# A change to a kernel

A Trainium2 kernel in raw Bass. Each change is traced through the code before it is run; then its result is given, and at the end why.

## The inputs

From the reference program:

~~~python
D_MODEL = 1024
BATCH = 1
SEQ = 256
DEPTH = 2
DEC_BATCH = 8
DEC_SEQ = 8
PAST_LEN = 1024
PAGE_SIZE = 128
N_MIXERS = 2
N_GDN_LAYERS = (DEPTH + 1) // 2
N_NSA_LAYERS = DEPTH // 2
RMS_EPS = 1e-6
GDN_QK_HEADS = 8
GDN_V_HEADS = 16
GDN_DK = 128
GDN_DV = 128
GDN_QK_DIM = GDN_QK_HEADS * GDN_DK
GDN_V_DIM = GDN_V_HEADS * GDN_DV
GDN_CONV_CH = 2 * GDN_QK_DIM + GDN_V_DIM
GDN_CONV_W = 4
GDN_CHUNK = 64
GDN_PROJ = GDN_CONV_CH + GDN_V_DIM + 2 * GDN_V_HEADS
NSA_HEADS = 16
NSA_KV_GROUPS = 4
NSA_GROUP_SIZE = NSA_HEADS // NSA_KV_GROUPS
NSA_DH = 64
NSA_Q_DIM = NSA_HEADS * NSA_DH
NSA_KV_DIM = NSA_KV_GROUPS * NSA_DH
NSA_N_KV = 6
NSA_N_GATES = 3
NSA_PROJ = NSA_Q_DIM + NSA_N_KV * NSA_KV_DIM + NSA_N_GATES * NSA_HEADS
CMP_STRIDE = 16
CMP_LEN = 2 * CMP_STRIDE
CMP_HIDDEN = 256
SEL_BLOCK = 64
SEL_TOPN = 8
WINDOW = 512
NSA_Q_BLOCK = 64
NEG_INF = -1e30
FORCE_SCORE = 1e9
D_FF = 2816
FFN_CONV_W = 3
kernel_name = "hybrid_gdn_nsa_convffn_step"
~~~

The reference program's inputs, by name, type and shape:

~~~text
x_prompt: float32 [1, 256, 1024]
x_sample: float32 [8, 8, 1024]
cache_nsa_kv: float32 [1, 80, 128, 4, 4, 64]
cache_nsa_win: float32 [1, 8, 512, 2, 4, 64]
state_gdn_s: float32 [1, 8, 16, 128, 128]
state_gdn_conv: float32 [1, 8, 3, 4096]
state_ffn_conv: float32 [2, 8, 2, 2816]
page_table: int32 [8, 8]
gdn_norm: float32 [1, 1024]
gdn_w_in: float32 [1, 1024, 6176]
gdn_conv_w: float32 [1, 4, 4096]
gdn_a_log: float32 [1, 16]
gdn_dt_bias: float32 [1, 16]
gdn_out_norm: float32 [1, 128]
gdn_w_out: float32 [1, 2048, 1024]
nsa_norm: float32 [1, 1024]
nsa_w_in: float32 [1, 1024, 2608]
nsa_cmp_pe: float32 [1, 2, 32, 64]
nsa_cmp_w1: float32 [1, 2, 32, 64, 256]
nsa_cmp_w2: float32 [1, 2, 256, 64]
nsa_w_out: float32 [1, 1024, 1024]
ffn_norm: float32 [2, 1024]
ffn_w_up: float32 [2, 1024, 5632]
ffn_conv_w: float32 [2, 3, 2816]
ffn_w_down: float32 [2, 2816, 1024]
final_norm: float32 [1024]
~~~

## The kernel

This version passes the check below. Parts that the changes do not touch are left out, as marked.

~~~python
from contextlib import ExitStack
import numpy as np
import concourse.bass as bass
from concourse import mybir
ALU = mybir.AluOpType
ACT = mybir.ActivationFunctionType
F32 = mybir.dt.float32
F32R = mybir.dt.float32r
I32 = mybir.dt.int32
AX = mybir.AxisListType
P = 128
D = 1024
# ... lines 13 to 15 left out
T = TP + TS
EPS = 1e-6
QKH, VH, DK = 8, 16, 128
# ... lines 19 to 23 left out
FF = 2816
# ... lines 25 to 61 left out
def constants():
    parts, where, at = [], {}, 0
# ... lines 64 to 75 left out
    pad = lambda a: np.concatenate([a, np.zeros((P - a.shape[0], a.shape[1]))])
# ... lines 77 to 84 left out
    low = [((t[:, None] >> k) % 2 == 1) & ((t[None, :] >> k) == (t[:, None] >> k) - 1) for k in range(7)]
# ... lines 86 to 135 left out
        self.sem, self.order, self.at, self.first = sem, order, 0, len(order) if lag else 1 if loop else 0
        self.index = {name: n for n, name in enumerate(order)}
        assert len(self.index) == len(order)
    def step(self, name):
        assert self.order[self.at] == name, (name, self.order[self.at])
        self.at = (self.at + 1) % len(self.order)
        return 1
    def count(self, name, it=0):
        return it * len(self.order) + self.index[name] + 1 + self.first
    def all_before(self, it, extra=0):
        return it * len(self.order) + extra + self.first
class Space:
    def __init__(self, low, high, cut, size):
        self.low, self.high, self.cut, self.size, self.at = low, high, cut, size, 0
    def take(self, *dims, parts=P, off=None):
        n = int(np.prod(dims))
        if off is None:
            off = self.at
            self.at += n
        assert off + n <= self.size and (off >= self.cut or off + n <= self.cut), (off, n)
        ap = self.high[0:parts, off - self.cut:off - self.cut + n] if off >= self.cut else self.low[0:parts, off:off + n]
        return shaped(ap, dims)
# ... lines 158 to 164 left out
def build(nc, ins, outs, where, base_cols):
    ctx = ExitStack()
    with ctx:
        def sem(name):
            return ctx.enter_context(nc.semaphore(name))
        def steps(name, order, loop=False, lag=False):
            return Steps(sem(name), order, loop, lag)
# ... lines 172 to 177 left out
        space = Space(sbuf_low, sbuf_high, cut, size)
        def rounded(name, ap):
            at = ap.offset + (cut if ap.tensor.name == sbuf_high.name else 0)
            dims = ap.shape[1:]
            n = int(np.prod(dims))
            twin = nc.alloc_sbuf_tensor_at(name, [P, n], F32R, offset=sbuf_at + 4 * at, align_bytes=4)
            return shaped(twin[:, 0:n], dims)
        tables = space.take(base_cols)
        def const(name, parts=P):
            at, n = where[name]
            return tables[0:parts, at:at + n]
        ident, ones = const("ident"), const("ones")
# ... lines 190 to 241 left out
        space.at = phase
# ... lines 243 to 248 left out
        for tb, rows in ((0, P), (1, P), (2, TS)):
# ... lines 250 to 274 left out
        def pe_start(pe):
# ... lines 276 to 287 left out
            pe.matmul(psum[:, SUM_BANK, 0:T], ones, rinv, start=True, stop=True).then_inc(pe_steps.sem, pe_steps.step("sum"))
# ... lines 289 to 299 left out
        def copy_turn(eng, n):
            pitch, dst, items, rows = turns[n]
# ... lines 302 to 328 left out
        def dve_start(dve):
# ... lines 330 to 336 left out
            def add_squares(c):
                sq = hT[:, :, CHUNKS[c]]
                dve.wait_ge(act_steps.sem, act_steps.count(f"square{c}"))
                dve.tensor_tensor(sq[:, 0:4], sq[:, 0:4], sq[:, 4:8], ALU.add).then_inc(dve_steps.sem, dve_steps.step(f"half{c}"))
                dve.wait_ge(dve_steps.sem, dve_steps.count(f"half{c}"))
                dve.tensor_tensor(sq[:, 0:2], sq[:, 0:2], sq[:, 2:4], ALU.add).then_inc(dve_steps.sem, dve_steps.step(f"quarter{c}"))
                dve.wait_ge(dve_steps.sem, dve_steps.count(f"quarter{c}"))
                dve.tensor_tensor(rinv[:, CHUNKS[c]], sq[:, 0, :], sq[:, 1, :], ALU.add).then_inc(dve_steps.sem, dve_steps.step(f"tile{c}"))
# ... lines 345 to 356 left out
            for k in range(KD + 1):
# ... lines 358 to 360 left out
                if k:
                    dve.wait_ge(x_hi, SPLITS["gdn_in"][0] + k)
                    dve.scalar_tensor_tensor(out=g_low_rounded(k - 1), in0=g_low(k - 1), scalar=1.0, in1=hT_rounded[:, k - 1, :],
                                             op0=ALU.mult, op1=ALU.subtract).then_inc(x_lo, 1)
            low_part(dve, "gdn_in", 1, KD * 2)
        class NormAhead:
# ... lines 367 to 381 left out
            def add(self, dve, k):
# ... lines 383 to 385 left out
                dve.tensor_tensor(rinv, rinv, conv_y[k % 2][:, 0:T], ALU.add).then_inc(self.dve_steps.sem, self.dve_steps.step(f"added{k}"))
# ... lines 387 to 390 left out
            def dve_tile(self, dve, k):
                dve.wait_ge(x_hi, SPLITS[self.units][0] + k + 1)
                dve.scalar_tensor_tensor(out=self.low_rounded(k), in0=xT[:, k, :], scalar=self.weight(k), in1=hT_rounded[:, k, :],
                                         op0=ALU.mult, op1=ALU.subtract).then_inc(x_lo, 1)
                if k:
                    self.add(dve, k)
            def pe_sum(self, pe):
                pe.wait_ge(self.dve_steps.sem, self.dve_steps.count(f"added{KD - 1}"))
                pe.matmul(psum[:, SUM_BANK, 0:T], ones, rinv, start=True, stop=True).then_inc(self.pe_steps.sem, self.pe_steps.step("sum"))
# ... lines 400 to 472 left out
        def low_part(eng, name, u, kn):
# ... lines 474 to 477 left out
            eng.tensor_tensor(ring_lo[w % RING][:, 0:kn * P], sl, hi[:, 0:kn * P], ALU.subtract).then_inc(lo_done, 1)
# ... lines 479 to 494 left out
        def multiply_unit(pe, name, i, j, tile, high, low, kn, lanes=(0, 1), from_tile=None):
# ... lines 496 to 536 left out
        def later_taps(dve, taps_done, tag, xp, y, taps, hist):
            n_out = TP + NB * (hist + TQ)
            for n in range(1, hist + 1):
                if n > 1:
                    dve.wait_ge(taps_done.sem, taps_done.count(f"{tag}t{n - 1}"))
                dve.scalar_tensor_tensor(out=y[:, 0:n_out], in0=xp[:, n:n + n_out], scalar=taps(n), in1=y[:, 0:n_out],
                                         op0=ALU.mult, op1=ALU.add).then_inc(taps_done.sem, taps_done.step(f"{tag}t{n}"))
# ... lines 544 to 548 left out
        space.at = phase
        qkv = space.take(NCT, T)
        z = space.take(VH, T)
        core = space.at
# ... lines 553 to 555 left out
        S3 = dict(tap=steps("gdn_first_tap", [f"tap{j}" for j in range(NTILE)]),
                  silu=steps("gdn_silu", [f"silu{j}" for j in range(NTILE)]),
                  conv=steps("gdn_conv", [x for j in range(NTILE) for x in conv_steps(f"{j}", GP)]))
# ... lines 559 to 562 left out
        def pe_gdn_in(pe):
# ... lines 564 to 566 left out
            with pe.Fori(0, NQ) as i:
                for j in range(4):
# ... lines 569 to 572 left out
                    for x in (2 * j, 2 * j + 1):
                        last = pe.transpose(psum[0:27, 4 + x // 4, (x % 4) * P:(x % 4 + 1) * P], tails[:, x, :], ident)
# ... lines 575 to 624 left out
        def pool_gdn_in(pool):
            pool.wait_ge(S1["act"].sem, S1["act"].count("g8"))
            pool.wait_ge(ab_split, 1)
            pool.tensor_tensor(w_ab_lo, w_ab, w_ab_hi, ALU.subtract).then_inc(ab_split, 1)
# ... lines 629 to 636 left out
        def dve_gdn_in(dve):
            for j in range(NCT):
                u, l = j // 2, j % 2
                dve.wait_ge(S3["tap"].sem, S3["tap"].count(f"tap{j}"))
                later_taps(dve, S3["conv"], f"{j}", xpg[l], conv_y[l], lambda n: gconv[:, j, NB * GP + n:NB * GP + n + 1], GP)
                if l == 0:
                    low_part(dve, "gdn_in", u + 2, KD * 2)
            for u in range(NCT // 2 + 2, 24):
# ... lines 645 to 660 stand in the diff
            act.wait_ge(ab_done, 1)
            act.wait_ge(small_in, 16 * 4)
            act.activation(gx[0], psum[0:VH, 7, 0:T], ACT.Exp, scale=-1.0).then_inc(act_steps.sem, act_steps.step("nbexp"))
            def squares(g):
                if g >= 2:
                    act.wait_ge(S4["pe"].sem, S4["pe"].count(f"sum{g - 2}"))
                act.activation(sq[g % 2], qkv[:, 4 * g:4 * g + 4, :], ACT.Square).then_inc(act_steps.sem, act_steps.step(f"sq{g}"))
# ... lines 668 to 674 left out
            act.activation(inv_qk, psum[0:VH, 4, 0:T], ACT.Sqrt, bias=eps_col[0:VH, :]).then_inc(act_steps.sem, act_steps.step("root"))
            act.wait_ge(act_steps.sem, act_steps.count("expn"))
            act.activation(gx[2], gx[2], ACT.Ln, bias=1.0).then_inc(act_steps.sem, act_steps.step("log"))
            act.activation(ea, a_log, ACT.Exp).then_inc(act_steps.sem, act_steps.step("ea"))
            act.wait_ge(dve_steps.sem, dve_steps.count("gap"))
            act.activation(rows4[:, C_E, :], gx[3], ACT.Exp).then_inc(act_steps.sem, act_steps.step("egap"))
            act.activation(gx[1], rows4[:, C_G, :], ACT.Exp).then_inc(act_steps.sem, act_steps.step("eg"))
# ... lines 682 to 694 stand in the diff
                dve.wait_ge(S4["pe"].sem, S4["pe"].count(f"wide{j}"))
                dve.scalar_tensor_tensor(out=qkv[:, j, :], in0=psum[:, j % 4, 0:T], scalar=float(DK) ** -0.5 if j < QKH else 1.0,
                                         in1=qkv[:, j, :], op0=ALU.mult, op1=ALU.mult).then_inc(dve_steps.sem, dve_steps.step(f"out{j}"))
            dve.wait_ge(act_steps.sem, act_steps.count("root"))
            dve.reciprocal(inv_qk, inv_qk).then_inc(dve_steps.sem, dve_steps.step("inv"))
            for j in range(8):
                normed(j)
            dve.wait_ge(act_steps.sem, act_steps.count("ea"))
            dve.tensor_tensor(gx[3], gx[3], gx[2], ALU.add).then_inc(dve_steps.sem, dve_steps.step("soft"))
            dve.wait_ge(dve_steps.sem, dve_steps.count("soft"))
            dve.tensor_scalar(gx[3], gx[3], ea, -1.0, ALU.mult, ALU.mult).then_inc(dve_steps.sem, dve_steps.step("g"))
            dve.wait_ge(dve_steps.sem, dve_steps.count("g"))
            dve.tensor_tensor_scan(rows4[:, C_G, :], const("carry", VH), gx[3], 0.0, ALU.mult, ALU.add).then_inc(dve_steps.sem, dve_steps.step("scan"))
            dve.wait_ge(dve_steps.sem, dve_steps.count("scan"))
            g = rows4[:, C_G, :]
            dve.tensor_tensor(gx[3][:, 0:TP].rearrange("p (a b) -> p a b", a=2),
                                     g[:, P - 1:TP:P].unsqueeze(2).to_broadcast([VH, 2, P]),
                                     g[:, 0:TP].rearrange("p (a b) -> p a b", a=2), ALU.subtract).then_inc(dve_steps.sem, dve_steps.step("gap0"))
            dve.tensor_tensor(seqs(gx[3][:, TP:T]), g[:, TP + TQ - 1:T:TQ].unsqueeze(2).to_broadcast([VH, NB, TQ]),
                                     seqs(g[:, TP:T]), ALU.subtract).then_inc(dve_steps.sem, dve_steps.step("gap"))
            for j in range(8, 12):
                normed(j)
# ... lines 717 to 722 stand in the diff
            turned = psum[:, 5, 0:3 * 4 * VH].rearrange("p (u c h) -> p u c h", u=3, c=4)
            dve.tensor_copy(gtok[:, 0:2], turned[:, 0:2]).then_inc(dve_steps.sem, dve_steps.step("tok"))
            dve.tensor_copy(gtok[TS:P, 2, C_N, :], turned[TS:P, 2, C_N, :])
            dve.tensor_copy(gtok[0:TS, 2], turned[0:TS, 2]).then_inc(dve_steps.sem, dve_steps.step("toks"))
        def pe_gates(pe):
            act_steps, dve_steps = S4["act"], S4["dve"]
# ... lines 729 to 734 left out
            def spread(j):
                if j >= 4:
                    pe.wait_ge(dve_steps.sem, dve_steps.count(f"out{j - 4}"))
                pe.matmul(psum[:, j % 4, 0:T], ident[0:VH, j:j + 1].to_broadcast([VH, P]), inv_qk, start=True, stop=True).then_inc(
                    S4["pe"].sem, S4["pe"].step(f"wide{j}"))
            pe.wait_ge(dve_steps.sem, dve_steps.count("inv"))
# ... lines 741 to 745 left out
            pe.wait_ge(dve_steps.sem, dve_steps.count("nb"))
            for u, (c0, n) in enumerate(((0, P), (P, P), (TP, TS))):
                for c in range(4):
                    at = (u * 4 + c) * VH
                    pe.transpose(psum[0:n, 5, at:at + VH], rows4[:, c, c0:c0 + n], ident[0:VH, 0:VH])
            at = (2 * 4 + C_N) * VH
            pe.matmul(psum[TS:P, 5, at:at + VH], gx[1][:, TP:T], ident[0:VH, 0:VH], start=True, stop=True).then_inc(S4["pe"].sem, S4["pe"].step("turned"))
        space.at = scratch
        W3 = 3 * P
        kS = space.take(W3)
        qS = space.take(T)
        hd = []
        for _ in range(2):
            start = space.at
# ... lines 760 to 766 stand in the diff
        kqmask = kmask_space[:, 0:NB * 2 * 32].rearrange("p (e b x c) -> p e b x c", e=2, b=4, x=2)
        for h in hd:
# ... lines 769 to 776 stand in the diff
        pair_of = lambda at, n: space.take(2, head_size, off=scratch + W3 + T)[:, :, at:at + n].rearrange("p h (c q j) -> p h c q j", q=4, j=32)
        at_blocks, bts_blocks = pair_of(T + W3, W3), pair_of(T + 2 * W3, W3)
        compact = [const("spare")[:, 192 * x:192 * (x + 1)] for x in range(4)]
        at_c, X_c, Y_c, P_c = (x.rearrange("p (h c j) -> p h c j", h=2, c=3) for x in compact)
        both = lambda names: [f"{x}{h}" for x in names for h in range(2)]
        S5 = dict(
            pe=steps("core_pe", ["gram0", "ktok", "gram"] + both(["rows"])
# ... lines 784 to 786 left out
            dve=steps("core_dve", both(["bts", "d", "cd", "at1"]) + ["atc", "ya", "yb", "x0"] + both(["at2"])
# ... lines 788 to 790 left out
            act=steps("core_act", both(["v"]) + ["ktok"] + both(["egc", "dec", "kdec", "r"]) + both(["qs"]) + both(["o"]) + ["k", "q"], lag=True),
            pool=steps("core_pool", ["lo0", "lo1", "kmask"] + [f"lo{m}" for m in range(2, 7)] + ["s0g0", "s0g1", "lo7", "spread0", "spread1"], lag=True))
        NC2 = 2 * NCMP
        UNITS_CMP = NB
        at = idle_at
        w1 = space.take(2, 16, CHID, off=at)
        w1_low, w1_high = (rounded(name, space.take(16, CHID, off=at + x * 16 * CHID)) for x, name in ((0, "w1_low"), (1, "w1_high")))
        at += 2 * 16 * CHID
        raw = [space.take(8, KV_DIM, off=at + x * 8 * KV_DIM) for x in range(2)]
        at += 16 * KV_DIM
        TURNED = 2
        turned = [space.take(4 * P, off=at + x * 4 * P) for x in range(TURNED)]
        turned_low = [rounded(f"turned_low{x}", turned[x]) for x in range(TURNED)]
        at += TURNED * 4 * P
        turned_high = [rounded(f"turned_high{x}", space.take(4 * P, off=o)) for x, o in ((0, at), (1, where["spare"][0] + 768))]
        at += 4 * P
        cmp_hid = [space.take(4 * NC2, off=xpg_at), space.take(4 * NC2, off=at)]
        at += 4 * NC2
        w2_cmp = space.take(4, DH, off=at)
        at += 4 * DH
        assert at <= cut
        ck_stage = space.take(2, NC2, off=gconv_at)
        cv_stage = space.take(2, KV_DIM, off=gconv_at + 2 * NC2, parts=NCMP)
# ... lines 814 to 821 left out
        C = dict(
            pe=steps("cmp_pe", ["t0", "t1", "u0"] + [x for m in range(2, 8) for x in (f"t{m}", f"u{m - 1}")] + ["h0", "u7", "o"], lag=True),
            act=steps("cmp_act", [f"{x}{m}" for m in range(8) for x in "cr"] + ["h0", "h1", "s"], loop=True))
        H_BANK, T_BANK = (5, 6), 7
        def sp_compress(sp):
# ... lines 827 to 830 left out
            def load_raw(g, v, x, taken=None):
                for n in range(2 * NPG):
                    page = sp.value_load(pages_sb[0:1, bass.ds(2 * NPG * g + NB * NPG * v + n, 1)], min_val=0, max_val=NPOOL - 1)
                    if n == 0 and taken is not None:
                        sp.wait_ge(C["pe"].sem, taken)
                    src = kv_sub[bass.ds(page, 1)].rearrange("o n s c -> (o n) s c")[:, 8 * x:8 * x + 8, v * KV_DIM:(v + 1) * KV_DIM]
                    sp.dma_start(raw[x][8 * n:8 * n + 8], src).then_inc(raw_in[x], 16)
            def store_pair(g, v):
                i = g + 4 * v
                for h in range(2):
                    sp.wait_ge(S5["dve"].sem, S5["dve"].count(f"snew{h}", i))
                    sp.dma_start(new[bass.ds(2 * i + h, 1)].rearrange("o k b v -> (o k) b v"), hd[h]["S0"]).then_inc(state_out, 16)
                    sp.dma_start(first[bass.ds(2 * i + h, 1)].rearrange("o k v -> (o k) v"), hd[h]["S"][:, 1, :]).then_inc(state_out, 16)
                sp.wait_ge(C["act"].sem, C["act"].count("s", i))
                if v == 0:
                    sp.dma_start(ck_dram[:, :, bass.ds(NC2 * g, NC2)], ck_stage).then_inc(cmp_out[0], 16)
                else:
                    sp.dma_start(cv_dram[:, bass.ds(2 * g, 2), :], cv_stage).then_inc(cmp_out[1], 16)
            def next_raw(g, v, x, i):
                load_raw(g, v, x, taken=C["pe"].count(f"t{4 * x + 3}", i))
            def load_w1_values(m):
                sp.wait_ge(C["pe"].sem, C["pe"].count(f"u{m}", 3))
                rows = ins["nsa_cmp_w1"][0, 1].rearrange("s d h -> (s d) h").rearrange("(a c p) h -> c p a h", p=P, a=2)
                sp.dma_start(w1[:, 0].rearrange("p (a c) h -> p c a h", a=2)[:, m], rows[m]).then_inc(w1_values_in[m], 16)
# ... lines 855 to 897 left out
        def hidden_part(pe, u, v, n):
# ... lines 899 to 902 left out
            for t, half, part in HIGH_FIRST[3 * piece:3 * piece + 3]:
# ... lines 904 to 906 left out
                rows = (turned_low if part == "low_rows" else turned_high)[m % TURNED][:, 8 * half:8 * half + 4 * NC2]
# ... lines 908 to 970 left out
        def pe_core_pair(pe, i, v):
# ... lines 972 to 991 left out
            for q, banks in ((0, A_BANK), (1, B_BANK)):
                for h in range(2):
# ... lines 994 to 996 left out
                    if q == 1:
                        last.then_inc(pe_steps.sem, pe_steps.step(f"rows{h}"))
# ... lines 999 to 1124 left out
        def take(act, i, x):
            if x == "k":
                return act.copy(kS[:, 0:T], one(qkv[:, bass.ds(QKH + i, 1), :]))
            return act.copy(qS, one(qkv[:, bass.ds(i, 1), :]))
        def act_core_pair(act, g, i, v):
# ... lines 1130 to 1132 left out
            for h in range(2):
                act.copy(hd[h]["v"][:, 0:T], one(qkv[:, bass.ds(2 * QKH + 2 * i + h, 1), :])).then_inc(act_steps.sem, act_steps.step(f"v{h}"))
# ... lines 1135 to 1137 left out
            for h in range(2):
                act.wait_ge(pe_steps.sem, pe_steps.count(f"rows{h}", i))
# ... lines 1140 to 1147 left out
            for h in range(2):
                for u in range(3):
                    last = act.activation(hd[h]["kdec"][:, u, :], ktok[:, u, :], ACT.Copy, scale=gtok[:, u, C_E, bass.ds(2 * i + h, 1)])
# ... lines 1151 to 1153 left out
            for h in range(2):
                act.wait_ge(pe_steps.sem, pe_steps.count(f"vtok{h}", i))
                for u in range(3):
                    r = P if u < 2 else TS
                    last = act.activation(hd[h]["R"][0:r, u, :], psum[0:r, A_BANK[h], u * P:(u + 1) * P], ACT.Copy,
                                          scale=gtok[0:r, u, C_B, bass.ds(2 * i + h, 1)])
                last.then_inc(act_steps.sem, act_steps.step(f"r{h}"))
            for h in range(2):
                act.wait_ge(pe_steps.sem, pe_steps.count(f"ks{h}", i))
                act.activation(hd[h]["vn"][TS:P, 2, :], psum[TS:P, B_BANK[h], 3 * P:4 * P], ACT.Copy,
                               scale=gtok[TS:P, 2, C_N, bass.ds(2 * i + h, 1)]).then_inc(act_steps.sem, act_steps.step(f"qs{h}"))
            copy_turned_rows(act, i, 6)
            copy_turned_rows(act, i, 7)
            for h in range(2):
                act.wait_ge(pe_steps.sem, pe_steps.count(f"o{h}", i))
                act.copy(one(o_heads[:, bass.ds(2 * i + h, 1), :]), psum[:, A_BANK[h], 0:T]).then_inc(act_steps.sem, act_steps.step(f"o{h}"))
            act.wait_ge(S5["pool"].sem, S5["pool"].count("kmask", i))
            for x in ("k", "q"):
                take(act, i + 1, x).then_inc(act_steps.sem, act_steps.step(x))
            hidden_silu(act, i, v, 0)
# ... lines 1174 to 1180 stand in the diff
            for h in range(2):
                rows_of(dve, 0, h).then_inc(dve_steps.sem, 2)
            dve.memset(kS[:, T:W3], 0.0).then_inc(pads, 1)
            for h in hd:
                for name in ("v", "at", "bts", "Y"):
                    dve.memset(h[name][:, T:W3], 0.0).then_inc(pads, 1)
            dve.wait_ge(pads, 9)
            for h in hd:
                dve.tensor_copy(h["qkd"][TS:P, TP:T], ident[TS:P, TS:P]).then_inc(pads, 1)
            col = lambda parts, u, c, i, h: gtok[0:parts, u, c, bass.ds(2 * i + h, 1)]
            with dve.Fori(0, QKH) as i:
                for h in range(2):
                    dve.wait_ge(pe_steps.sem, pe_steps.count(f"rows{h}", i))
                    dve.tensor_tensor(hd[h]["bts"][:, 0:T], psum[:, B_BANK[h], 0:T], const("strict3"), ALU.mult).then_inc(dve_steps.sem, dve_steps.step(f"bts{h}"))
                for h in range(2):
                    dve.wait_ge(act_steps.sem, act_steps.count(f"egc{h}", i))
                    for u, (c0, n) in enumerate(((0, P), (P, P), (TP, TS))):
                        last = dve.tensor_scalar(hd[h]["dec"][:, c0:c0 + n], psum[:, A_BANK[h], c0:c0 + n], col(P, u, C_G, i, h), 0.0,
                                                 ALU.subtract, ALU.min)
                    last.then_inc(dve_steps.sem, dve_steps.step(f"d{h}"))
                for h in range(2):
                    dve.wait_ge(act_steps.sem, act_steps.count(f"dec{h}", i))
                    dve.tensor_tensor(hd[h]["dec"], hd[h]["dec"], const("causal3"), ALU.mult).then_inc(dve_steps.sem, dve_steps.step(f"cd{h}"))
# ... lines 1204 to 1207 left out
                    dve.tensor_tensor(hd[h]["at"][:, 0:TP], psum[:, GQ_BANK, 0:TP], hd[h]["dec"][:, 0:TP], ALU.mult)
                    dve.tensor_tensor(hd[h]["at"][:, TP:T], psum[:, A_BANK[0], G_COLS], hd[h]["dec"][:, TP:T], ALU.mult).then_inc(dve_steps.sem, dve_steps.step(f"at1{h}"))
# ... lines 1210 to 1216 left out
                dve.tensor_tensor(six(compact[2]), six(compact[0]), const("block_level0T").unsqueeze(1).to_broadcast([P, 6, 32]),
                                  ALU.mult).then_inc(dve_steps.sem, dve_steps.step("ya"))
                dve.wait_ge(dve_steps.sem, dve_steps.count("ya", i))
                dve.tensor_tensor(Y_c, const("block_eye").rearrange("p (c j) -> p c j", c=3).unsqueeze(1).to_broadcast([P, 2, 3, 32]), Y_c,
                                  ALU.subtract).then_inc(dve_steps.sem, dve_steps.step("yb"))
# ... lines 1222 to 1224 left out
                    dve.tensor_tensor(hd[h]["at"][:, 0:T], hd[h]["at"][:, 0:T], hd[h]["bts"][:, 0:T], ALU.mult).then_inc(dve_steps.sem, dve_steps.step(f"at2{h}"))
                for k in range(1, SMALL):
# ... lines 1227 to 1229 left out
                    if k < 3:
                        dve.tensor_tensor(six(compact[3]), six(psum[:, B_BANK[0], 0:192]), const(f"block_level{k}").unsqueeze(1).to_broadcast([P, 6, 32]),
                                          ALU.mult).then_inc(dve_steps.sem, dve_steps.step(f"cp{k}"))
                    else:
                        for h in range(2):
                            last = dve.tensor_tensor(P_c[:, h, 0:2, :], out_of(B_BANK[0])[:, h], const(f"block_level{k}").unsqueeze(1).to_broadcast([P, 2, 32]), ALU.mult)
# ... lines 1236 to 1241 left out
                    dve.tensor_tensor(X_c[:, :, 0:nc_, :], X_c[:, :, 0:nc_, :], out_of(B_BANK[1]), ALU.subtract).then_inc(dve_steps.sem, dve_steps.step(f"cx{k}"))
# ... lines 1243 to 1247 left out
                own = const("own_block").rearrange("p (q j) -> p q j", q=4)
# ... lines 1249 to 1253 left out
                for k in range(SMALL, LEVELS):
                    n = TP
                    for h in range(2):
                        dve.wait_ge(pe_steps.sem, pe_steps.count(f"p{k}{h}", i))
                        pair = lambda ap: ap.rearrange("p (a b) -> p a b", a=2)
                        dve.tensor_tensor(pair(hd[h]["P"][:, 0:n]), pair(psum[:, A_BANK[h], 0:n]),
                                          const(f"level{k}").unsqueeze(1).to_broadcast([P, 2, P]), ALU.mult).then_inc(dve_steps.sem, dve_steps.step(f"p{k}{h}"))
                    for x, nm, banks in (("x", "X", A_BANK), ("y", "Y", B_BANK)):
                        if x == "x" and k == LEVELS - 1:
                            continue
                        for h in range(2):
                            dve.wait_ge(pe_steps.sem, pe_steps.count(f"{x}{k}{h}", i))
                            dve.tensor_tensor(hd[h][nm][:, 0:n], hd[h][nm][:, 0:n], psum[:, banks[h], 0:n], ALU.subtract).then_inc(dve_steps.sem, dve_steps.step(f"{x}{k}{h}"))
                for h in range(2):
                    dve.wait_ge(pe_steps.sem, pe_steps.count(f"ks{h}", i))
                    dve.wait_ge(act_steps.sem, act_steps.count(f"r{h}", i))
                    dve.scalar_tensor_tensor(out=hd[h]["R"][0:TS, 2, :], in0=psum[0:TS, B_BANK[h], 3 * P:4 * P], scalar=col(TS, 2, C_N, i, h),
                                                    in1=hd[h]["R"][0:TS, 2, :], op0=ALU.mult, op1=ALU.add).then_inc(dve_steps.sem, dve_steps.step(f"rs{h}"))
# ... lines 1272 to 1279 left out
                for h in range(2):
                    dve.wait_ge(pe_steps.sem, pe_steps.count(f"ks1{h}", i))
                    dve.scalar_tensor_tensor(out=hd[h]["R"][:, 1, :], in0=psum[:, B_BANK[h], P:2 * P], scalar=col(P, 1, C_N, i, h),
                                                    in1=hd[h]["R"][:, 1, :], op0=ALU.mult, op1=ALU.add).then_inc(dve_steps.sem, dve_steps.step(f"r1{h}"))
# ... lines 1284 to 1286 left out
                for h in range(2):
# ... lines 1288 to 1290 left out
                    dve.scalar_tensor_tensor(out=hd[h]["S"][:, 1, :], in0=hd[h]["S"][:, 0, :], scalar=hd[h]["egc"][:, TP - 1:TP],
                                                    in1=psum[:, B_BANK[h], 3 * P:4 * P], op0=ALU.mult, op1=ALU.add).then_inc(dve_steps.sem, dve_steps.step(f"s2{h}"))
# ... lines 1293 to 1295 left out
                for h in range(2):
# ... lines 1297 to 1299 left out
                    dve.tensor_tensor(x, x, psum[:, A_BANK[h]:A_BANK[h] + 2, :], ALU.add).then_inc(dve_steps.sem, dve_steps.step(f"snew{h}"))
# ... lines 1301 to 1310 left out
        def split_w1(pool, v, m):
# ... lines 1312 to 1316 left out
            pool.tensor_tensor(part(w1_low), part(w1[:, 0]), part(w1_high), ALU.subtract).then_inc(w1_split, 1)
        def pool_core_pair(pool, g, i, v, split=False):
            def low_rows(m):
# ... lines 1320 to 1322 left out
                pool.tensor_tensor(turned_low[m % TURNED], turned[m % TURNED], turned_high[m % TURNED], ALU.subtract).then_inc(
# ... lines 1324 to 1335 left out
            for h in range(2):
                pool.dma_start(hd[h]["S0"], st[bass.ds(2 * i + h, 1)].rearrange("o k b v -> (o k) b v")).then_inc(state_in, 16)
# ... lines 1338 to 1344 left out
            for h in range(2):
                pool.wait_ge(dve_steps.sem, dve_steps.count(f"vns{h}", i))
                pool.tensor_tensor(hd[h]["spread"][0:TS], hd[h]["vn"][0:TS, 2, :].unsqueeze(1).to_broadcast([TS, 4, P]),
                                   const("tok_four", TS).unsqueeze(2).to_broadcast([TS, 4, P]), ALU.mult).then_inc(pool_steps.sem, pool_steps.step(f"spread{h}"))
        space.at = scratch
# ... lines 1350 to 1372 left out
        def pe_gate_norm(pe):
# ... lines 1374 to 1379 left out
            pe.wait_ge(S6["dve"].sem, S6["dve"].count("inv"))
            for j in range(VH):
                if j >= 4:
                    pe.wait_ge(S6["dve"].sem, S6["dve"].count(f"out{j - 4}"))
                pe.matmul(psum[:, SPREAD_BANKS[j % 4], 0:T], ident[0:VH, j:j + 1].to_broadcast([VH, P]), inv16, start=True, stop=True).then_inc(
                    S6["pe"].sem, S6["pe"].step(f"wide{j}"))
        def dve_gate_norm(dve):
# ... lines 1387 to 1394 left out
            dve.reciprocal(inv16, inv16).then_inc(dve_steps.sem, dve_steps.step("inv"))
            for j in range(VH + 1):
# ... lines 1397 to 1401 left out
                if j:
                    dve.wait_ge(x_hi, SPLITS["gdn_out"][0] + j)
                    dve.tensor_tensor(o_lo[:, j - 1, :], z[:, j - 1, :], o_hi[:, j - 1, :], ALU.subtract).then_inc(x_lo, 1)
# ... lines 1405 to 1407 left out
        def pe_add(pe, name, high, low, kn, from_tile=None):
# ... lines 1409 to 1413 left out
        def add_tile(dve, name, j):
            dve.wait_ge(unit_done, product_count(name, 0, j, 1))
            dve.tensor_tensor(xT[:, j, :], xT[:, j, :], bank(name, j, 1)[:, 0:T], ALU.add).then_inc(lane_free[1], 1)
        def ffn_stage(l, norm, next_norm):
# ... lines 1418 to 1426 left out
            rows = space.take(FF, parts=18, off=dead)
# ... lines 1428 to 1475 left out
            def act(eng):
# ... lines 1477 to 1485 left out
                def copy_rows(g, n):
                    eng.wait_ge(tails_turned, g + 1)
                    eng.copy(rows[:, 512 * g:512 * g + n * P], psum[0:nt, 4, 0:n * P]).then_inc(rows_copied, 1)
# ... lines 1489 to 1513 left out
            def dve(eng):
# ... lines 1515 to 1528 left out
                def hidden_low(u):
                    eng.wait_ge(x_hi, SPLITS[down][0] + u + 1)
                    eng.scalar_tensor_tensor(out=hidden_lo[:, u, :], in0=hid[:, u, :], scalar=1.0, in1=hidden_hi[:, u, :], op0=ALU.mult, op1=ALU.subtract).then_inc(x_lo, 1)
# ... lines 1532 to 1555 left out
            def pool(eng):
# ... lines 1557 to 1563 left out
                eng.dma_start(outs["ffn_conv_prompt"][l].rearrange("b w c -> (b w) c"), rows[0:FP, :]).then_inc(stored, 16)
                eng.dma_start(outs["ffn_conv_sample"][l].rearrange("b w c -> (b w) c"), rows[FP:nt, :]).then_inc(stored, 16)
# ... lines 1566 to 1568 left out
        def nsa_stages():
# ... lines 1570 to 1653 left out
            def pool_in(pool):
# ... lines 1655 to 1660 left out
                pool.tensor_tensor(w_gate_lo, w_gate, w_gate_hi, ALU.subtract).then_inc(gate_split, 1)
# ... lines 1662 to 1753 left out
            def act_rows(act):
# ... lines 1755 to 1761 left out
                def copy_hidden_rows(kv, name):
                    act.wait_ge(R["dve"].sem, R["dve"].count("zero"))
# ... lines 1764 to 1772 left out
                for n, (tb, rows, q) in enumerate(groups):
                    if n % 2:
                        act.wait_ge(pe_steps.sem, pe_steps.count(f"g{n}"))
                        act.copy(rows_dst(tb, rows, q), psum[0:rows, n % 4, :]).then_inc(act_steps.sem, act_steps.step(f"g{n}"))
# ... lines 1777 to 1779 left out
            def dve_rows(dve):
                dve_steps, pe_steps, act_steps = R["dve"], R["pe"], R["act"]
                dve.memset(z_rows[64:P], 0.0).then_inc(dve_steps.sem, dve_steps.step("zero"))
                sub_copies(dve, "dve")
                dve.wait_ge(act_steps.sem, act_steps.count("gexp"))
                dve.tensor_scalar(gates48, gates48, 1.0, None, ALU.add).then_inc(dve_steps.sem, dve_steps.step("den"))
                dve.wait_ge(dve_steps.sem, dve_steps.count("den"))
                dve.reciprocal(gates48, gates48).then_inc(dve_steps.sem, dve_steps.step("gate"))
                for n, (tb, rows, q) in enumerate(groups):
                    if n % 2 == 0:
                        dve.wait_ge(pe_steps.sem, pe_steps.count(f"g{n}"))
                        dve.tensor_copy(rows_dst(tb, rows, q), psum[0:rows, n % 4, :]).then_inc(dve_steps.sem, dve_steps.step(f"g{n}"))
# ... lines 1792 to 1799 left out
                dve.tensor_tensor(gate_wide, gate_p[0:TS, 2, :].unsqueeze(1).to_broadcast([TS, NB, 48]),
                                         const("tok_seq", TS).unsqueeze(2).to_broadcast([TS, NB, 48]), ALU.mult).then_inc(dve_steps.sem, dve_steps.step("gwide"))
# ... lines 1802 to 1805 left out
                dve.tensor_reduce(gate_s, gate_pick.rearrange("p b (h c) -> p b c h", c=3), AX.X, ALU.add).then_inc(dve_steps.sem, dve_steps.step("gsum"))
# ... lines 1807 to 1880 left out
            def stream_mixed(sp):
# ... lines 1882 to 1896 left out
                with sp.Fori(0, NB) as it:
# ... lines 1898 to 1907 left out
                    sp.dma_start(v_win, win_rows[bass.ds(it, 1)].rearrange("o p t c -> (o p) t c")[:, :, KV_DIM:]).then_inc(v_in, 16)
# ... lines 1909 to 1946 left out
            def pe_turn_compressed(pe, it):
                pe.wait_ge(A["dve"].sem, A["dve"].count("pcmp", it))
                pe.transpose(psum[:, Z_BANK, 0:P], sc_wide, ident).then_inc(A["pe"].sem, A["pe"].step("pc"))
# ... lines 1950 to 1975 left out
            def pe_mixed_part(pe, i, gp, last=False):
# ... lines 1977 to 2032 left out
                pe.transpose(psum[0:TS, Z_BANK, P:2 * P], sw[:, WIN:], ident).then_inc(ps.sem, ps.step("ptn"))
# ... lines 2034 to 2082 left out
                pe.transpose(psum[:, Z_BANK, 0:P], o_wide, ident).then_inc(ps.sem, ps.step("ot"))
# ... lines 2084 to 2087 left out
            def act_take_values(act, it):
                act.copy(cv_now, one(cv[:, bass.ds(it, 1), :])).then_inc(A["act"].sem, A["act"].step("cv"))
# ... lines 2090 to 2157 left out
            def dve_compressed_max(dve, it):
                a = A["dve"]
                dve.wait_ge(A["pe"].sem, A["pe"].count("cmp", it))
                dve.tensor_tensor(sc, psum[:, Y_BANK, 0:NCMP], table("bias_cmp"), ALU.add).then_inc(a.sem, a.step("scmp"))
# ... lines 2162 to 2172 left out
            def dve_rank(dve, it):
# ... lines 2174 to 2182 left out
                dve.tensor_tensor(cmpg, cmpg, cmpe, ALU.add).then_inc(a.sem, a.step("gte"))
                dve.wait_ge(a.sem, a.count("gte", it))
                dve.tensor_reduce(rank, cmpg, AX.X, ALU.add).then_inc(a.sem, a.step("rank"))
# ... lines 2186 to 2203 left out
            def dve_mixed_part(dve, i, gp, last=False):
# ... lines 2205 to 2210 left out
                for h in range(2):
                    dve.scalar_tensor_tensor(out=s0[:, h], in0=table("dist0").unsqueeze(1).to_broadcast([P, 2, P]), scalar=slopes[h],
                                             in1=psum[:, P_BANK[h], 0:256].rearrange("p (a b) -> p a b", a=2), op0=ALU.mult, op1=ALU.add).then_inc(ds.sem, ds.step(f"s0{h}"))
                for h in range(2):
                    dve.scalar_tensor_tensor(out=sc_p[:, h].rearrange("p (a b) -> p a b", a=2), in0=table("cdist", 2), scalar=slopes[h],
                                             in1=psum[:, P_BANK[h], 256:288].rearrange("p (a b) -> p a b", a=2)[:, :, 0:PCMP], op0=ALU.mult, op1=ALU.add).then_inc(ds.sem, ds.step(f"sc{h}"))
# ... lines 2217 to 2222 left out
                dve.tensor_tensor(sw[:, 0:WIN], psum[:, X_BANK[2], :], table("bias_win"), ALU.add).then_inc(ds.sem, ds.step("swin"))
                dve.tensor_tensor(sw[:, WIN:], psum[:, Y_BANK, 128:128 + TS], new, ALU.add).then_inc(ds.sem, ds.step("swn"))
# ... lines 2225 to 2227 left out
                dve.tensor_tensor(ss[:, 0:PAST].rearrange("p (a b) -> p a b", a=2), psum[:, X_BANK[0]:X_BANK[1] + 1, :], table("bias_sel", 2), ALU.add).then_inc(ds.sem, ds.step("ssel"))
                dve.tensor_tensor(ss[:, PAST:], psum[:, Y_BANK, 64:64 + TS], new, ALU.add).then_inc(ds.sem, ds.step("ssn"))
# ... lines 2230 to 2232 left out
                dve.tensor_tensor(blocks, blocks, pen.unsqueeze(2).to_broadcast([P, n14, SELB]), ALU.add).then_inc(ds.sem, ds.step("spen"))
# ... lines 2234 to 2251 left out
                dve.tensor_reduce(o_tok[:, 0, :, bass.ds(DH * i, DH)], o_parts[:, :, 0:3, :].rearrange("p h b d -> p h d b"), AX.X, ALU.add).then_inc(ds.sem, ds.step("reda"))
                dve.wait_ge(ps.sem, ps.count("sb", i))
                for h in range(2):
                    dve.scalar_tensor_tensor(out=s1[:, h], in0=table("dist1").unsqueeze(1).to_broadcast([P, 2, TP]), scalar=slopes[h],
                                             in1=psum[:, P_BANK[h], :].rearrange("p (a b) -> p a b", a=2), op0=ALU.mult, op1=ALU.add).then_inc(ds.sem, ds.step(f"s1{h}"))
# ... lines 2257 to 2259 left out
                dve.reciprocal(sm[:, 1:3], sm[:, 1:3]).then_inc(ds.sem, ds.step("inv"))
                dve.wait_ge(ds.sem, ds.count("inv", i))
# ... lines 2262 to 2275 left out
                parts = mixed_parts.rearrange("p (b d) -> p b d", b=3)
                dve.tensor_tensor(parts, psum[:, X_BANK[2], 0:3 * DH].rearrange("p (b d) -> p b d", b=3), cc.unsqueeze(2).to_broadcast([P, 3, DH]), ALU.mult).then_inc(ds.sem, ds.step("mul"))
                dve.wait_ge(ds.sem, ds.count("mul", i))
                dve.tensor_reduce(o_s, parts.rearrange("p b d -> p d b"), AX.X, ALU.add).then_inc(ds.sem, ds.step("red"))
# ... lines 2280 to 2286 left out
                dve.tensor_reduce(o_tok[:, 1, :, bass.ds(DH * i, DH)], o_parts[:, :, 3:6, :].rearrange("p h b d -> p h d b"), AX.X, ALU.add).then_inc(ds.sem, ds.step("redb"))
# ... lines 2288 to 2291 left out
                for e in range(2):
                    dve.tensor_copy(hT[64 * e:64 * e + DH, :, bass.ds(TP + TQ * i, TQ)], ot[:, :, e, :]).then_inc(ds.sem, ds.step(f"oT{e}"))
# ... lines 2294 to 2325 left out
            def dve_out(dve):
# ... lines 2327 to 2329 left out
                for k in range(KD):
                    dve.wait_ge(x_hi, SPLITS["nsa_out"][0] + k + 1)
                    dve.tensor_tensor(out_lo[:, k, :], hT[:, k, :], out_hi[:, k, :], ALU.subtract).then_inc(x_lo, 1)
                for n in range(1, 4):
                    low_part(dve, "nsa_out", n, KD * 2)
                for n in range(4):
                    for l in range(2):
                        dve.wait_ge(tile_done[l], product_count("nsa_out", 0, n, l))
                        x = xT[:, 2 * n + l, :]
                        dve.tensor_tensor(x, x, bank("nsa_out", n, l)[:, 0:T], ALU.add).then_inc(lane_free[l], 1)
# ... lines 2340 to 2458 left out
        def _(pe):
            project, rows, mixed, prompt_turn, project_out = nsa["pe"]
# ... lines 2461 to 2491 left out
        def _(act):
            project, rows, mixed, prompt_turn, project_out = nsa["act"]
# ... lines 2494 to 2523 left out
        def _(dve):
            project, rows, mixed, prompt_turn, project_out = nsa["dve"]
# ... lines 2526 to 2555 left out
        def _(pool):
            project, rows, mixed = nsa["pool"]
# ... lines 2558 to 2612 left out
~~~

## The check

Each version is built for the chip and then run in the instruction-level simulator with its race detector on. The run must end, and the outputs must be finite and agree with the reference within bounds. A version can fail by a data race, a semaphore race, a deadlock, NaN or inf, wrong values, a read of memory that it has not written, or a refusal by the build. The simulator fills memory that was never written with NaN and refuses most reads of bytes that still belong to an earlier tile.

## Change 1, to the kernel above

~~~diff
--- before.py
+++ after.py
@@ -645,16 +645,20 @@
                 low_part(dve, "gdn_in", u, KD * 2)
         space.at = core
         rows4 = space.take(4, T, parts=VH)
+        LOW_AT = 32
+        rows_split = space.take(2, T, parts=LOW_AT + VH, off=core)
+        head_pick = const("spare")[0:LOW_AT + VH, 1280:1280 + VH + 2]
         gtok = space.take(3, 4, VH)
         scratch = space.at
         gx = [space.take(T, parts=VH) for _ in range(4)]
+        rows_high = rounded("gate_rows_high", space.take(2, T, off=scratch + 2 * T))[0:VH]
         ea = space.take(1, parts=VH)
         sq = [space.take(4, T) for _ in range(2)]
         inv_qk = space.take(T, parts=VH)
         C_G, C_B, C_E, C_N = range(4)
         S4 = dict(pe=steps("gates_pe", [f"sum{g}" for g in range(4)] + [f"wide{j}" for j in range(VH)] + ["turned"]),
-                  dve=steps("gates_dve", ["pad", "dt", "relu", "den", "beta", "inv"] + [f"out{j}" for j in range(8)] + ["soft", "g", "scan", "gap0", "gap"]
-                            + [f"out{j}" for j in range(8, 12)] + ["nb"] + [f"out{j}" for j in range(12, VH)] + ["tok", "toks"]),
+                  dve=steps("gates_dve", ["pad", "zero", "dt", "relu", "den", "beta", "inv"] + [f"out{j}" for j in range(8)] + ["soft", "g", "scan", "gap0", "gap"]
+                            + [f"out{j}" for j in range(8, 12)] + ["nb", "high", "low"] + [f"out{j}" for j in range(12, VH)] + ["tok", "toks"]),
                   act=steps("gates_act", ["nbexp", "sq0", "sq1", "sq2", "sq3", "abs", "expn", "root", "log", "ea", "egap", "eg"]))
         def act_gates(act):
             act_steps, dve_steps = S4["act"], S4["dve"]
@@ -682,13 +686,17 @@
         def dve_gates(dve):
             dve_steps, act_steps = S4["dve"], S4["act"]
             dve.memset(gtok, 0.0).then_inc(dve_steps.sem, dve_steps.step("pad"))
+            dve.memset(rows_split[0:LOW_AT], 0.0).then_inc(dve_steps.sem, dve_steps.step("zero"))
             dve.wait_ge(ab_done, 1)
+            dve.tensor_tensor(head_pick, ident[0:LOW_AT + VH, 0:VH + 2], ident[0:LOW_AT + VH, LOW_AT:LOW_AT + VH + 2], ALU.add)
+            dve.tensor_copy(ones_rounded, ones)
             dve.wait_ge(small_in, 16 * 4)
             dve.tensor_scalar(gx[1], psum[0:VH, 6, 0:T], dt_bias, None, ALU.add).then_inc(dve_steps.sem, dve_steps.step("dt"))
             dve.wait_ge(dve_steps.sem, dve_steps.count("dt"))
             dve.tensor_scalar(gx[3], gx[1], 0.0, None, ALU.max).then_inc(dve_steps.sem, dve_steps.step("relu"))
             dve.wait_ge(act_steps.sem, act_steps.count("nbexp"))
             dve.tensor_scalar(gx[0], gx[0], 1.0, None, ALU.add).then_inc(dve_steps.sem, dve_steps.step("den"))
+            dve.wait_ge(dve_steps.sem, dve_steps.count("zero"))
             dve.wait_ge(dve_steps.sem, dve_steps.count("den"))
             dve.reciprocal(rows4[:, C_B, :], gx[0]).then_inc(dve_steps.sem, dve_steps.step("beta"))
             def normed(j):
@@ -717,6 +725,9 @@
             dve.wait_ge(act_steps.sem, act_steps.count("eg"))
             dve.scalar_tensor_tensor(out=rows4[:, C_N, :], in0=rows4[:, C_B, :], scalar=-1.0, in1=gx[1],
                                             op0=ALU.mult, op1=ALU.mult).then_inc(dve_steps.sem, dve_steps.step("nb"))
+            dve.tensor_scalar(rows_high, rows4[:, 0:2, :], 1.0, None, ALU.mult).then_inc(dve_steps.sem, dve_steps.step("high"))
+            dve.wait_ge(dve_steps.sem, dve_steps.count("high"))
+            dve.tensor_tensor(rows_split[LOW_AT:LOW_AT + VH], rows4[:, 0:2, :], rows_high, ALU.subtract).then_inc(dve_steps.sem, dve_steps.step("low"))
             for j in range(12, VH):
                 normed(j)
             dve.wait_ge(S4["pe"].sem, S4["pe"].count("turned"))
@@ -760,7 +771,7 @@
             h = dict(X=space.take(T), v=space.take(W3), at=space.take(W3), bts=space.take(W3), egc=space.take(T),
                      qkd=space.take(T), qd=space.take(T), kdec=space.take(3, P), S=space.take(2, P), S0=space.take(NB, P))
             h["spread"] = space.take(NB // 2, P, off=start)
-            h["rows"] = space.take(2, T, parts=32 + VH, off=space.at)
+            h["rows"] = rounded(f"head_rows{len(hd)}", space.take(2, T, off=space.at))
             h["R"], h["vn"] = space.take(3, P), space.take(3, P)
             hd.append(h)
         ktok = space.take(3, P)
@@ -769,8 +780,9 @@
             h["P"] = h["bts"]
             h["Y"] = space.take(W3)
             h["dec"] = h["Y"][:, 0:T]
-        row_src = [hd[h]["rows"][32 * h:32 * h + VH] for h in range(2)]
-        row_ones = [ones[32 * h:32 * h + VH, :] for h in range(2)]
+        ones_rounded = rounded("ones_rounded", const("spare")[:, 1300:1300 + P])
+        row_src = [hd[h]["rows"][64 * h:64 * h + LOW_AT + VH] for h in range(2)]
+        row_ones = [ones_rounded[64 * h:64 * h + LOW_AT + VH, :] for h in range(2)]
         o_heads = qkv[:, 2 * QKH:, :]
         SMALL, LEVELS = 5, 7
         head_size = 320 + 3 * W3 + 3 * T + W3 + 2 * P + NB * P + 6 * P
@@ -1174,7 +1186,7 @@
             hidden_silu(act, i, v, 1)
             stage_compressed(act, g, i, v)
         def rows_of(dve, i, h):
-            return dve.tensor_scalar(row_src[h], rows4[:, 0:2, :], ident[0:VH, bass.ds(2 * i + h, 1)], None, ALU.mult)
+            return dve.tensor_scalar(row_src[h], rows_split, head_pick[:, bass.ds(2 * i + h, 1)], None, ALU.mult)
         def dve_core(dve):
             dve_steps, pe_steps, act_steps, pool_steps = S5["dve"], S5["pe"], S5["act"], S5["pool"]
             dve.sem_inc(dve_steps.sem, dve_steps.first - 4)
~~~

### Trace

1. Hunks in order.
   - Hunk 1 adds `LOW_AT = 32`. `rows_split` is two planes of T columns on 48 partitions at `core`, the bytes of `rows4` planes 0 and 1. `head_pick` is spare columns 1280:1298. `rows_high` is an F32R view at `scratch + 2 * T`. New DVE steps are "zero", "high" and "low".
   - Hunk 2 adds a memset of `rows_split[0:LOW_AT]`, the build of `head_pick`, a copy into `ones_rounded`, and a wait on "zero".
   - Hunk 3 adds "high" and "low" after "nb".
   - Hunk 4 turns `h["rows"]` into an F32R view over all partitions.
   - Hunk 5 places `ones_rounded` at spare columns 1300:1428 and moves `row_src` and `row_ones` to partitions 0:48 and 64:112.
   - Hunk 6 makes `rows_of` read `rows_split` and `head_pick`.

2. Step order. The list begins pad, zero, dt, relu, den, beta, inv, and the code issues exactly that. Later it holds nb, high, low, out12, and the code matches. `Steps.step` raises no assertion, and counts come from names, so existing waits shift by themselves.

3. Do the picks select the right rows? Row p < 16 of `head_pick` has its 1 in column p from the first ident slice. Row 32+p has its 1 in column p from `ident[..., 32:50]`. Rows 16 and 17 have a 1 in columns 16 and 17, but `rows_split` is zero there. The loop runs i = 0..7. If i+1 = 8 is prepared ahead, it asks for columns 16 and 17, inside the 18 columns. Indices and shapes hold.

4. Are all 48 partitions of `rows_split` written?
   - Partitions 0:32 get zero. Then 0:16 get beta in plane 1 and the scan in plane 0.
   - Partitions 16:32 stay zero.
   - Partitions 32:48 get "low".
   No NaN remains. Beta overwrites zeroed bytes, and `dve.wait_ge(... count("zero"))` stands before it.

5. Does `rows_high` destroy live data? `scratch + 2 * T` is gx[2] and gx[3]. The last reader of gx[3] is ACT's "egap", issued before "eg", and DVE waits for "eg" before "nb". ScalarE is a strict FIFO. gx[2] is read by "soft", which DVE waits on. PE's late read is `gx[1][:, TP:T]`, outside the range. This overlap closes.

6. Is the arithmetic sound? The full row in partitions 0:16 is rounded on its write into `row_src`. The remainder `rows4 - rows_high` sits in 32:48. Summing both against ones restores the row closely. Precision is not a suspicion.

7. Operand legality.
   - "low" has both SBUF inputs starting at partition 0 and writes at 32, so its inputs share a quadrant.
   - `head_pick` has both inputs at partition 0.
   - `rows_of` reads its tensor and pointer scalar at partition 0 and writes at 0 or 64.
   - The row matmuls have 48 rows starting at 0 or 64, allowed start partitions, and both operands are F32R. Their call lines are left out.

8. Does the larger `rows` area hurt R or vn? It covers 640 columns: R (384) and vn blocks 0 and 1 (256). vn block 2 begins at 640, untouched. The printed R writes to block 2 stop at partition 64. The loop's call of `rows_of` is left out.

9. Spare columns. The printed occupants end at 4*192 = 768 and 768+512 = 1280. The new ones reach 1428. The width of "spare" is left out, so it is undecided.

10. The "zero" memset precedes `ab_done`. The neighbouring `gtok` memset also does, but at `core + 4T`, which says nothing about `core`. The earlier layout at `core` is left out, so this stays an unproved risk.

11. Who orders `head_pick` and `ones_rounded`? Neither instruction increments. The next DVE increment is "dt", and DVE waits for "dt". VectorE is a strict FIFO, so the wait on "dt" covers both older writes. PE reaches `ones_rounded` only after the DVE increments that release the row matmuls.

12. Who orders "low" before its first reader? The writer is
   `dve.tensor_tensor(rows_split[LOW_AT:LOW_AT + VH], ...).then_inc(... step("low"))`.
   The first reader is `rows_of(dve, 0, h)` at the head of `dve_core`, which reads all of `rows_split`. The printed DVE waits issued after "low" are:
   - wide12 to wide15, inside `normed`;
   - "turned";
   - in `dve_core`, `sem_inc` and then `rows_of` directly, with no wait printed.

13. Could those PE counts imply "low" indirectly? `spread(12)` waits for out8, and `spread(15)` waits for out11. Both precede nb, high and low in DVE order. "turned" follows PE's `wait_ge(... count("nb"))`, and nb precedes "low". With "nb" at n, "high" is n+1 and "low" is n+2; PE asks only for n. ACT's last DVE wait is "gap", older still. No printed chain reaches "low".

14. Does being on one engine settle it? The Trainium skill's VectorE page says the DRAIN does not make a same-engine read-after-write safe, and that a same-engine read-after-write is treated as needing a semaphore. It also says one intervening DVE op removed the stale read on silicon, and here out12..out15, tok and toks intervene. Real values would therefore probably be right. A race detector that follows semaphores, however, sees a write and a read of partitions 32:48 without a wait. The printed code puts waits on such pairs: soft to g, g to scan, high to low.

15. Was the same pair ordered before the change? The old `rows_of` read `rows4` planes 0 and 1. The scan was waited on by "scan". Beta was covered through inv, since PE waits on "inv" and DVE waits on wide0. Every read byte was ordered. The change adds the first source written after the last covered count. The caller lines between `dve_gates` and `dve_core` are left out, so a wait there would close the pair; none is printed.

16. Weighing. Values, masks, aliases and step order come out consistent. The outstanding faults are the unordered "low" to `rows_of` pair, which rests on printed lines and holds on every schedule, and behind it the early "zero" memset and the spare width, both resting on unseen lines. No cycle appears, because the added waits look only at older DVE steps. The forecast is a data race on `rows_split[32:48]`, with real doubt over a hidden wait in the caller and over whether the detector objects across several intervening DVE instructions.

Verdict before the run: it fails with a data race (chance of passing: 46 in 100).

### Result

The version passed the check. It also gave the right result on a Trainium2 chip.

## Why change 1 passed

A near version read memory that it had not written, or went out of bounds:

~~~text
RuntimeError: Attempt to read data for sbuf tensor ones_rounded_67 (id: 27) accessed memory that's potentially conflicting with
  - sbuf_resident (line 173, 
~~~

From that version to this one:

~~~diff
--- before.py
+++ after.py
@@ -690,4 +690,5 @@
             dve.wait_ge(ab_done, 1)
             dve.tensor_tensor(head_pick, ident[0:LOW_AT + VH, 0:VH + 2], ident[0:LOW_AT + VH, LOW_AT:LOW_AT + VH + 2], ALU.add)
+            dve.tensor_copy(ones_rounded, ones)
             dve.wait_ge(small_in, 16 * 4)
             dve.tensor_scalar(gx[1], psum[0:VH, 6, 0:T], dt_bias, None, ALU.add).then_inc(dve_steps.sem, dve_steps.step("dt"))
@@ -780,5 +781,5 @@
             h["Y"] = space.take(W3)
             h["dec"] = h["Y"][:, 0:T]
-        ones_rounded = rounded("ones_rounded", ones)
+        ones_rounded = rounded("ones_rounded", const("spare")[:, 1300:1300 + P])
         row_src = [hd[h]["rows"][64 * h:64 * h + LOW_AT + VH] for h in range(2)]
         row_ones = [ones_rounded[64 * h:64 * h + LOW_AT + VH, :] for h in range(2)]
~~~

The most breakable place is the F32R name `ones_rounded`. The near version made it a second tensor over the bytes of `ones`: `rounded("ones_rounded", ones)`. No printed line wrote those bytes under that name, and the simulator refused the read as "potentially conflicting with" `sbuf_resident`. The message names the reading tensor but not the instruction; the matmuls that take `row_ones` are the likely readers.

This version moves the view to `const("spare")[:, 1300:1300 + P]` and fills all of it with `dve.tensor_copy(ones_rounded, ones)`. The rule, taken from the message and the two differing lines, is that for most reads an aliased tensor needs its own write before it is read. The other new views keep it: "high" writes `rows_high` before "low" reads it, and `rows_of` writes the whole 48-partition `row_src` slices.

The copy has no increment, but DVE later waits for "dt", which a younger DVE instruction increments, and `rows_of(...).then_inc(dve_steps.sem, 2)` comes later still.

"low" to `rows_of` has no printed covering wait. Between them stand `normed(12)` to `normed(15)` and the `gtok` copies. The VectorE page says one intervening DVE op removed the stale read on trn2. The run shows the detector did not object; whether from that distance or an unprinted wait, it does not show.

The trace in hindsight. Step 14 rests on the printed lines alone. It quoted the page's finding that one intervening DVE op removes the stale read, counted out12 to out15, tok and toks in between, and then asserted that a detector "that follows semaphores" would still see a race. Neither the code nor a page states how the detector judges a distant pair on one in-order engine. Step 16 raised this to a fault that "holds on every schedule". The unprinted caller lines that step 15 names should have left it a doubt. Steps 12 and 13 are right that no printed wait covers "low".

Step 11 visited `ones_rounded` but asked only about order. It never asked under which tensor name the bytes are written, the question that separates this version from the near one. `nc.alloc_sbuf_tensor_at(name, ...)` shows a separate tensor, and `dve.tensor_copy(ones_rounded, ones)` answers the question.

The early "zero" memset of step 10 and the spare width of step 9 stand in the passing version too, and caused no failure. The counts 640, 1280 and 1428 are right.

To carry over. When a change reads bytes through a newly allocated alias, find the instruction that writes the whole slice under that alias before the first read. Do not call a same-engine pair on VectorE a certain race when lines between write and read are left out of the print: a wait or an explicit drain may stand there.
